# A change to a kernel

A Trainium2 kernel in raw Bass. Each change is traced through the code before it is run; then its result is given, and at the end why.

## The inputs

From the reference program:

~~~python
D_MODEL = 1024
BATCH = 1
SEQ = 256
DEPTH = 1
GRID_W = 64
CTX_LEN = 256
N_MIXERS = 2
N_HEADS = 16
HEAD_DIM = D_MODEL // N_HEADS
NA_MAX_ROWS = 8
NA_COLS = 16
POOL_SIZES = (2, 4, 8, 16)
N_POOL_GROUPS = len(POOL_SIZES)
POOL_GROUP_DIM = D_MODEL // N_POOL_GROUPS
N_EXPERTS = 32
TOP_K = 4
D_EXPERT = D_MODEL
SWIGLU_LIMIT = 7.0
SWIGLU_ALPHA = 1.702
RMS_EPS = 1e-6
N_ATTN_LAYERS = (DEPTH + N_MIXERS - 1) // N_MIXERS
N_POOL_LAYERS = DEPTH // N_MIXERS
kernel_name = 'hybrid_natten_pool_moe_dit'
_drawn_inputs = setup_inputs
def setup_inputs(seed: int = 0) -> dict:
    key = jax.random.key(seed)
    ks = jax.random.split(key, 20)
    f32 = jnp.float32
    D = D_MODEL
    nrm = lambda k, shape, s: jax.random.normal(k, shape, f32) * s
    return {
        'x': nrm(ks[0], (BATCH, SEQ, D), 1.0),
        'c': nrm(ks[1], (BATCH, D), 1.0),
        'ctx': nrm(ks[2], (BATCH, CTX_LEN, D), 1.0),
        'c_ctx': nrm(ks[3], (D,), 1.0),
        'ada_w': nrm(ks[4], (DEPTH, D, 6 * D), 0.5 * D ** -0.5),
        'ada_b': nrm(ks[5], (DEPTH, 6 * D), 0.02),
        'norm_g': 1.0 + nrm(ks[6], (DEPTH, 4, D), 0.05),
        'na_w_qkv': nrm(ks[7], (N_ATTN_LAYERS, D, 3 * D), D ** -0.5),
        'na_w_o': nrm(ks[8], (N_ATTN_LAYERS, D, D), D ** -0.5),
        'na_rpb': nrm(ks[9], (N_ATTN_LAYERS, N_HEADS, 2 * NA_MAX_ROWS - 1, 2 * NA_COLS - 1), 0.1),
        'pool_w': nrm(ks[10], (N_POOL_LAYERS, N_POOL_GROUPS, POOL_GROUP_DIM, POOL_GROUP_DIM), POOL_GROUP_DIM ** -0.5),
        'pool_b': nrm(ks[11], (N_POOL_LAYERS, N_POOL_GROUPS, POOL_GROUP_DIM), 0.02),
        'pool_scale': 1.0 + nrm(ks[12], (N_POOL_LAYERS, D), 0.1),
        'moe_w_router': nrm(ks[13], (DEPTH, D, N_EXPERTS), D ** -0.5),
        'moe_b_router': nrm(ks[14], (DEPTH, N_EXPERTS), 0.01),
        'moe_w_up': nrm(ks[15], (DEPTH, N_EXPERTS, D, 2 * D_EXPERT), D ** -0.5),
        'moe_b_up': nrm(ks[16], (DEPTH, N_EXPERTS, 2 * D_EXPERT), 0.02),
        'moe_w_down': nrm(ks[17], (DEPTH, N_EXPERTS, D_EXPERT, D), D_EXPERT ** -0.5),
        'moe_b_down': nrm(ks[18], (DEPTH, N_EXPERTS, D), 0.02),
    }
def setup_inputs(seed=0):
    import zlib
    import numpy as np
    out = dict(_drawn_inputs(seed))
    spreads = {}
    factors = {'na_rpb': 4.332, 'moe_b_up': 8.0, 'moe_b_down': 8.0, 'moe_b_router': 2.778}
    for name, (base, spread) in spreads.items():
        noise = np.random.default_rng([zlib.crc32(name.encode()), seed]).standard_normal(out[name].shape)
        drawn = base * np.exp(spread * noise) if base else spread * noise
        out[name] = __import__('jax').numpy.asarray(drawn.astype(out[name].dtype))
    for name, factor in factors.items():
        out[name] = (out[name] * factor).astype(out[name].dtype)
    return out
~~~

## The kernel

This version passes the check below. Parts that the changes do not touch are left out, as marked.

~~~python
from contextlib import ExitStack
import concourse.bass as bass
import numpy as np
from concourse import mybir
from concourse.alu_op_type import AluOpType as ALU
F32 = mybir.dt.float32
F32R = mybir.dt.float32r
BF16 = mybir.dt.bfloat16
I32 = mybir.dt.int32
ACT = mybir.ActivationFunctionType
AX = mybir.AxisListType
P = 128
D = 1024
TOK = 256
CTX = 256
KC = D // P
HEADS, HD = 16, 64
GRID_W, ROWS, WIN = 64, 4, 16
RPB_ROWS, RPB_COLS = 15, 31
# ... lines 20 to 35 left out
HALF = 512
RING = 12
ADA0, KK, VV, ADA1, WO = 0, 12, 16, 20, 28
# ... lines 39 to 44 left out
Q_BANK = 4
PER, UPS = 6, 4
BUFS = 9
RING_PAIR = {0: 6, 1: 8, 2: 4, 5: 10, 6: 0, 7: 2}
BIAS_SLOTS, BIAS_ROWS = 10, 6
SUMS_AT = 5
def build(nc, x, c, ctx_in, c_ctx, ada_w, ada_b, norm_g, w_qkv, w_o, rpb, w_router, b_router,
          w_up, b_up, w_down, b_down, out):
    with ExitStack() as st:
        def sb(name, shape, dt=F32):
# ... lines 55 to 61 left out
        bank = [pair[i // 2][:, i % 2, :] for i in range(8)]
        ring_low = also("ring_low", [P, RING, 2048])
# ... lines 64 to 70 left out
        hT_low = hT_low_mem[:, :].rearrange("p (k t) -> p k t", k=KC)
# ... lines 72 to 75 left out
        kT = kT_mem[:, :].rearrange("p (k t) -> p k t", k=KC)
# ... lines 77 to 107 left out
        h_high = [m.rearrange("p (k t) -> p k t", k=2) for m in (mod_high[0], mod_high[1], mod_high[2], mod_high[3][:, :])]
# ... lines 109 to 124 left out
        w_high = [pT_high[:, :], gain_high]
        ident = sb("ident", [P, P])
        ones = sb("ones", [P, P])
        before = sb("before", [P, P])
# ... lines 129 to 149 left out
        xe = hT_mem[:, 0:HALF]
# ... lines 151 to 155 left out
        rT, count, first = tables[0:E, 0:TOK], tables[0:E, 259:260], tables[0:E, 260:261]
        classes = tables[0:E, 264:266]
        heavy, small_one, my_turn, twice, over, done = (tables[0:E, a:a + 1] for a in range(264, 270))
        middle_turn, heavy_lead, chosen_turn, upto, left, small_lead, at_half = (tables[0:E, a:a + 1] for a in range(272, 279))
# ... lines 160 to 165 left out
        zeros = sb("zeros", [1, P + HALF], BF16)
# ... lines 167 to 177 left out
        ring_free = sem("ring_free")
        split_step, x_split, ctx_high, ctx_split = sem("split_step"), sem("x_split"), sem("ctx_high"), sem("ctx_split")
        w_split, split_used = sem("w_split"), sem("split_used")
# ... lines 181 to 195 left out
        sums_done, v_zero, w_rounded = sem("sums_done"), sem("v_zero"), sem("w_rounded")
        ssq_ready, ms_ready, rstd_ready = sem("ssq_ready"), sem("ms_ready"), sem("rstd_ready")
        mod_ready, tr_done, tr_act = sem("mod_ready"), sem("tr_done"), sem("tr_act")
        proj_done, proj_act, proj_dve = sem("proj_done"), sem("proj_act"), sem("proj_dve")
# ... lines 200 to 225 left out
        def chunk_here(eng, n):
            twice = any(n % RING in chunks for chunks in ADA0_CHUNKS)
            eng.wait_ge(slot_in[n % RING], 16 * (n // RING + 1 + twice))
        def expert_chunk_here(eng, p, j):
            eng.wait_ge(expert_in[j], p * 16 + 16)
        def slot_of(n):
            return (n + 8) % RING
        def tiles(b):
            rows = HALF_SLOTS if isinstance(b, int) and b < FIXED and PLACE_OF[b] in HALVES else SLOTS
            return P // rows, rows, D * rows // P
        def expert_chunk(p, j):
            i = (PER * p + j) % BUFS
            if i == 3:
                return kT_mem[:, :]
            if i == 4:
                return tokens[:, :, :].rearrange("p a d -> p (a d)")
            if i == 8:
# ... lines 243 to 252 stand in the diff
            return (QQ[s // 2] if s < KC else KK + (s - KC) // 2)
        def step_columns(s):
            return slot_of(step_chunk(s)), slice(D * (s % 2), D * (s % 2) + D)
        def token_rows(src):
            return src[0].rearrange("(t p) d -> p t d", p=P)
        def by_row(t):
# ... lines 259 to 261 left out
        def sums_past(n):
            return SUMS.index(n) + 1
        def group_of(n):
            return (tuple(range(ADA1, ADA1 + KC)), ADA2)[0 if n < ADA1 + KC else 1]
        def two_rows(b):
            return by_row(q_mem[:, HALF * b:HALF * b + HALF])
# ... lines 268 to 273 left out
        def wpair(n, i):
            return ring[:, slot_of(n + i // 2), D * (i % 2):D * (i % 2) + D]
        def load_bias(eng, h):
            s = h % BIAS_SLOTS
            for half in range(2):
                first = (h * RPB_ROWS + 5 - half) * RPB_COLS + 15 - (GRID_W - 1)
                src = bass.AP(rpb.tensor, first, [[1, GRID_W], [RPB_COLS, BIAS_ROWS], [1, GRID_W]])
                dst = bias[64 * half:64 * half + 64, s, :]
                eng.dma_start(dst.rearrange("p (i c) -> p i c", i=BIAS_ROWS), src).then_inc(in_bias[s], 16)
        def number_of_blocks(eng):
            eng.wait_ge(tables_ready, 1)
            return eng.value_load(total_i[0:1, 0:1], min_val=FIXED + 1, max_val=FIXED + 1 + MAX_EXTRA)
        LAST_BANKS = ((6, 7), (0, 1))
# ... lines 287 to 306 stand in the diff
                    return ada_k[ADA2.index(n), :, 4096:6144]
                return wo_2k[n - WO, :, :, :]
            def load_modulation(x, i):
                n = ADA0_CHUNKS[x][i]
                rows = ada_w[0].rearrange("(i k p) n -> i p k n", p=P, k=4)[i]
                for kind in range(2):
                    c0 = D * kind + TOK * x
                    sp.dma_start(wpair(n, kind).rearrange("p (k c) -> p k c", k=4), rows[:, :, c0:c0 + TOK]).then_inc(slot_in[n % RING], 16)
            def load(n):
                if n in ADA2:
                    chain = group_of(n - RING)
                    sp.wait_ge(sums_done, sums_past(chain[chain.index(n - RING) + 1]))
                elif n >= RING:
                    sp.wait_ge(ring_free, n - RING + 1)
# ... lines 321 to 327 stand in the diff
                load_modulation(x_, 0)
                load_modulation(x_, 1)
                load(QQ[x_])
            sp.dma_start(tokens[:, 2:4, :], token_rows(ctx_in)).then_inc(in_ctx, 16)
            load_modulation(3, 0)
            load_modulation(3, 1)
            load(QQ[3])
            for n in range(KK, ADA1 + 4):
                load(n)
            sp.wait_ge(tr_done, 8)
            for i, n in enumerate((32, 33, 24, 34, 25, 35, 44, 26, 36, 27, 37, 28, 38, 29, 30, 31)):
                load(n)
                if i < BIAS_SLOTS:
                    load_bias(sp, i)
            up_2k = w_up[0].rearrange("e (j p k) n -> e j p (k n)", p=P, k=2)
            down_4k = w_down[0].rearrange("e (j p k) n -> e j p (k n)", p=P, k=4)
            def load_chunk(e, j, p):
                src = (up_2k[bass.ds(e, 1), j] if j < UPS else down_4k[bass.ds(e, 1), j - UPS])
                sp.dma_start(expert_chunk(p, j), src.rearrange("a p n -> (a p) n")).then_inc(expert_in[j], 16)
            def load_expert(e, p, chunks=range(PER)):
                for j in chunks:
                    sp.wait_ge(ring_free, EXP + PER * p + j - BUFS + 1)
                    sp.wait_ge(expert_in[j], 16 * p)
                    load_chunk(e, j, p)
            def spread(g):
                sp.wait_ge(mod_rows_ready, g + 1)
                for j in range(4):
                    row = mod[2 * g + j // 2][:, HALF * (j % 2):HALF * (j % 2) + HALF]
                    for q in range(4):
                        sp.dma_start(row[32 * q:32 * q + 32, :], mod_rows[g][32 * j:32 * j + 32, :]).then_inc(in_mod[g], 16)
                for j in range(2):
                    at = 32 * j if g else 64 + 32 * j
                    sp.dma_start(ada_rows[KC * g + 4 * j:KC * g + 4 * j + 4, :],
                                 mod_rows[g][at:at + 1, :].rearrange("a (m p) -> a m p", p=P)).then_inc(in_rows, 16)
            def rest_of_bias(h):
                sp.wait_ge(bias_used, 2 * ((h - BIAS_SLOTS) // 2 + 1))
# ... lines 364 to 381 stand in the diff
            sp.wait_ge(bias_used, DUOS)
            load_chunk(0, 4, 0)
            sp.wait_ge(bup_split, 1)
            load_chunk(0, 5, 0)
            for j in range(2):
                sp.wait_ge(ring_free, ADA1 + 2 * j + 2)
                sp.wait_ge(expert_in[j], 16)
                load_chunk(SECOND, j, 1)
            sp.wait_ge(h2_ready, 2)
            sp.wait_ge(expert_in[2], 16)
            load_chunk(SECOND, 2, 1)
            load_expert(SECOND, 1, range(3, PER))
            sp.wait_ge(tables_ready, 1)
            for p in range(2, FIXED_PLACES):
                b = PLACE_OF.index(p)
                load_expert(sp.value_load(whose_i[0:1, b:b + 1], min_val=0, max_val=E - 1), p)
            last_block = number_of_blocks(sp)
            with sp.Fori(FIXED, last_block) as b:
                e = sp.value_load(whose_i[0:1, bass.ds(b, 1)], min_val=0, max_val=E - 1)
                for j in range(PER - 1):
                    sp.wait_ge(ring_free, b * PER + (EXP + PER * (FIXED_PLACES - FIXED - 1) + j + 1))
                    if j != UPS - 1:
                        load_chunk(e, j, FIXED_PLACES)
                        continue
                    for half, landed in enumerate((expert_in[j], last_up_in)):
                        n = slice(2 * D * half, 2 * D * half + 2 * D)
                        rows = up_2k[bass.ds(e, 1), j].rearrange("a p n -> (a p) n")
                        sp.dma_start(expert_chunk(FIXED_PLACES, j)[:, n], rows[:, n]).then_inc(landed, 16)
                sp.wait_ge(ring_free, b * PER + (EXP + PER * (FIXED_PLACES - FIXED - 1) + PER))
                for half, landed in enumerate((expert_in[PER - 1], last_in)):
                    n = slice(2 * D * half, 2 * D * half + 2 * D)
                    rows = down_4k[bass.ds(e, 1), 1].rearrange("a p n -> (a p) n")
                    sp.dma_start(expert_chunk(FIXED_PLACES, PER - 1)[:, n], rows[:, n]).then_inc(landed, 16)
            for t in range(2):
                for i in range(2):
                    h = slice(HALF * i, HALF * i + HALF)
                    sp.wait_ge(fin_ready, 2 * t + (i + 1))
                    sp.dma_start(out[0][P * t:P * t + P, h], tmp[:, t, h]).then_inc(out_done, 16)
            sp.wait_ge(out_done, 64)
        @block.gpsimd
        def _(pool):
# ... lines 423 to 443 left out
            def powers(k, cols):
                pool.wait_ge(ms_ready, k + 1)
                g.tensor_tensor(rstd[:, k, 0:cols], ms[:, k, 0:cols], neghalf[:, 0:1].to_broadcast([P, cols]),
                                ALU.pow).then_inc(rstd_ready, 1)
            pool.wait_ge(adab_zero, 1)
            b0 = ada_b[0][0:2 * D].rearrange("(s x j n) -> s j x n", s=2, x=4, j=2)
            for r in range(2):
                for kind in range(2):
                    at = r + 64 * kind
                    pool.dma_start(adab[at:at + 33:32, 0, :].rearrange("j (x n) -> j x n", x=4), b0[kind]).then_inc(in_adab, 16)
# ... lines 454 to 478 left out
            for j in range(4):
                pool.wait_ge(ctx_high, j + 1)
                g.tensor_tensor(hT_low[:, 2 * j:2 * j + 2, TOK:2 * TOK], hT[:, 2 * j:2 * j + 2, TOK:2 * TOK],
                                h_high[j][:, :, TOK:2 * TOK], ALU.subtract).then_inc(ctx_split, 1)
            pool.wait_ge(rowsT_done, 4)
            for g_, j, i in ((0, 0, 1), (0, 1, 1), (1, 0, 2), (1, 1, 2), (1, 2, 3), (1, 3, 3)):
                h = slice(HALF * (j % 2), HALF * (j % 2) + HALF)
                pool.dma_start(gain_rows[32 * j:32 * j + 32, g_, :],
                               norm_g[0][i:i + 1, h].to_broadcast([32, HALF])).then_inc(in_gain, 16)
# ... lines 488 to 495 left out
            for m in range(DUOS):
# ... lines 497 to 507 left out
        def _(sc):
# ... lines 509 to 513 left out
            def squares(t):
                s.activation(kT_mem[:, D * t:D * t + D], tokens[:, t, :], ACT.Square,
# ... lines 516 to 523 left out
            s.activation(gcol[:, :], bank[1][:, 2 * KC:4 * KC], ACT.Copy).then_inc(gcol_ready, 1)
            s.activation(condT[:, :, 0:2], bank[1][:, 0:2 * KC].rearrange("p (r k) -> p k r", r=2),
                         ACT.Copy).then_inc(cond_ready, 1)
            def take_tokens(i):
                sc.wait_ge(tr_done, i + 1)
                t, k0 = i // 2, 4 * (i % 2)
                s.activation(hT[:, k0:k0 + 4, P * t:P * t + P], bank[TR_BANK[i]][:, :].rearrange("p (k t) -> p k t", k=4),
                             ACT.Copy).then_inc(tr_act, 1)
            def modulate_odd(part, chunks):
                for k in chunks:
                    h = hT[:, k, TOK * part:TOK * part + TOK]
                    s.activation(h, h, ACT.Identity, bias=hcol[:, ada_row(k), ada_group(k), part:part + 1],
                                 scale=scol[:, ada_row(k), ada_group(k), part:part + 1]).then_inc(mod_act, 1)
# ... lines 537 to 541 left out
            s.activation(v_mem[:, :], ones[:, 0:1].to_broadcast([P, 4 * D]), ACT.Copy, scale=0.0).then_inc(v_zero, 1)
            sc.wait_ge(v_zero, 1)
            sc.dma_start(v_mem[0:1, :], ada_b[0][2 * D:6 * D].rearrange("(a n) -> a n", a=1)).then_inc(in_adab_rest, 16)
# ... lines 545 to 555 left out
            modulate_odd(1, range(1, KC, 2))
            for b in range(0, KC // 2, 2):
                sc.wait_ge(proj_done, b + 1)
                s.activation(two_rows(b), backwards(q_bank(b)), ACT.Copy, scale=HD ** -0.5).then_inc(proj_act, 1)
            def round_weights(s_):
                chunk_here(sc, step_chunk(s_))
# ... lines 562 to 578 stand in the diff
                    sc.wait_ge(pT_done, m - 1)
                for j in range(2):
                    s.activation(probs[2 * (m % 2) + j], pair[m % 2][:, j, :], ACT.Exp, bias=nmax[:, m % 2, j:j + 1],
                                 accum_out=psum_p[:, m % 2, j:j + 1]).then_inc(exp_ready, 1)
            def take_probsT(m):
                sc.wait_ge(pT_done, m + 1)
                if m >= 2:
                    sc.wait_ge(o_done, m - 1)
                a = 2 * (m % 2)
# ... lines 588 to 594 stand in the diff
            def take_exp_gate(t):
                sc.wait_ge(exp_gate_in, t + 1)
                s.activation(small[:, 8 + t, :], small[:, t, :], ACT.Exp, bias=nmax[:, 0, t:t + 1]).then_inc(exp_gate, 1)
            def take_x1T(t, half):
                i = 2 * t + half
                sc.wait_ge(x1T_done, i + 1)
                s.activation(x1T[:, 4 * half:4 * half + 4, P * t:P * t + P], bank[i][:, :].rearrange("p (k t) -> p k t", k=4),
                             ACT.Copy).then_inc(x1T_ready, 1)
            def take_part_logit(t):
                sc.wait_ge(part_logit_done, t + 1)
                s.activation(part_logit[:, t, :], bank[4 + 2 * t][:, 0:P], ACT.Copy).then_inc(part_logit_ready, 1)
            sc.wait_ge(s_done, DUOS)
# ... lines 607 to 611 left out
            for t in range(2):
                if t == 1:
                    sc.wait_ge(ssq_ready, 7)
                for i in range(2):
                    if (t, i) != (1, 1):
                        sc.wait_ge(wo_done, 2 * t + i + 1)
                    else:
                        sc.wait_ge(ring_free, EXP)
                    s.activation(junk[:, HALF * i:HALF * i + HALF], bank[4 + 2 * t + i][:, :], ACT.Square,
                                 accum_out=ssq2[:, t, i:i + 1]).then_inc(ssq_ready, 1)
                if t == 1:
                    for half in range(2):
                        take_x1T(0, half)
# ... lines 625 to 628 left out
            for half in range(2):
                take_x1T(1, half)
# ... lines 631 to 633 left out
            def take_xe(b):
                sc.wait_ge(gather_done, b + 1)
                s.activation(xe, bank[3][:, :], ACT.Copy).then_inc(xe_ready, 1)
            def take_xT(b):
                sc.wait_ge(xeT_done, b + 1)
                s.activation(xT, bank[3][:, :].rearrange("p (j s) -> p j s", j=4), ACT.Copy).then_inc(xT_ready, 1)
            take_xe(0)
            sc.wait_ge(gT_done, 1)
            s.activation(gT, bank[7][0:E, 0:TOK], ACT.Copy).then_inc(gT_ready, 1)
            take_xT(0)
            sc.wait_ge(rT_done, 1)
            s.activation(rT, bank[7][0:E, 0:TOK], ACT.Copy).then_inc(rT_ready, 1)
            def block_step(b, is_first=False, xT_first=True):
# ... lines 647 to 650 left out
                s.activation(comb_gates, bank[4][:, 0:TOK], ACT.Copy, accum_out=gate_slot[:, :]).then_inc(slot_gates, 1)
# ... lines 652 to 655 left out
                s.activation(aT[:, 2:4, :], bank[4][:, 0:TOK].rearrange("p (j s) -> p j s", j=2),
                             ACT.Copy).then_inc(aT_act, 1)
# ... lines 658 to 663 left out
                s.activation(y_high, bank[2][:, :], ACT.Copy, scale=gate_slot[:, 0:1]).then_inc(y_ready, 1)
# ... lines 665 to 681 left out
        def _(ve):
# ... lines 683 to 696 left out
            def make_turns():
# ... lines 698 to 700 left out
                turns = {0: 0, 1: 1} | {p: 2 + i for i, p in enumerate(list(TWICE) + middles + list(HALVES))}
# ... lines 702 to 720 left out
            def mean_squares(k, src, cols):
                d.tensor_scalar(ms[:, k, 0:cols], src, 1.0 / D, EPS, ALU.mult, ALU.add).then_inc(ms_ready, 1)
            def begin_norm(part):
                ve.wait_ge(ssq_ready, 2 * part + 2)
                mean_squares(part, ssq[:, 2 * part:2 * part + 2], 2)
            def norm_tokens(part):
                ve.wait_ge(rstd_ready, part + 1)
                for t in range(2 * part, 2 * part + 2):
                    d.tensor_scalar(tokens[:, t, :], tokens[:, t, :], rstd[:, part, t % 2:t % 2 + 1], None,
                                    ALU.mult).then_inc(mod_ready, 1)
            def sum_rows(i):
                n = SUMS[i]
                chain = group_of(n)
                k = chain.index(n)
                chunk_here(ve, n)
                if k == 0:
                    ve.wait_ge(in_adab_rest, 16)
                    at = 0 if n == ADA1 else 2 * D
                    so_far = v_mem[:, at:at + 2 * D]
                else:
                    ve.wait_ge(sums_done, sums_past(chain[k - 1]))
                    so_far = wchunk(chain[k - 1])
                d.scalar_tensor_tensor(wchunk(n), wchunk(n), condT[:, k, 0:1], so_far, ALU.mult, ALU.add).then_inc(sums_done, 1)
            def add_rows(x_):
                n = slice(P * x_, P * x_ + P)
                ve.wait_ge(ring_free, ADA0_FREED[x_])
                ve.wait_ge(in_adab, 64)
                d.tensor_tensor(adab[:, 0, n], bank[x_ % 2][:, n], adab[:, 0, n], ALU.add).then_inc(rows_ready, 1)
            def take_columns(x_):
                n = slice(P * x_, P * x_ + P)
# ... lines 751 to 753 left out
                cols = bank[2 + x_ % 2][:, n].rearrange("p (j s) -> p j s", j=4)
                gains = gcol[:, 2 * x_:2 * x_ + 2]
                for part in range(2):
                    d.scalar_tensor_tensor(scol[:, x_, :, part], cols[:, 2:4, part], 1.0, gains, ALU.add, ALU.mult).then_inc(cols_ready, 1)
                    d.tensor_copy(hcol[:, x_, :, part], cols[:, 0:2, part]).then_inc(cols_ready, 1)
                ve.wait_ge(cols_ready, 4 * x_ + 4)
            def modulate_even(part, chunks):
                for k in chunks:
                    h = hT[:, k, TOK * part:TOK * part + TOK]
                    d.tensor_scalar(h, h, scol[:, ada_row(k), ada_group(k), part:part + 1],
                                    hcol[:, ada_row(k), ada_group(k), part:part + 1], ALU.mult, ALU.add).then_inc(mod_dve, 1)
            def split_x(j):
# ... lines 766 to 768 left out
                step(d.tensor_copy(h_high[j][:, :, 0:TOK], h))
                d.tensor_tensor(hT_low[:, 2 * j:2 * j + 2, 0:TOK], h, h_high[j][:, :, 0:TOK], ALU.subtract).then_inc(x_split, 1)
            def high_ctx(j):
                ve.wait_ge(mod_dve, 4 + j + 1)
                ve.wait_ge(mod_act, 4 + j + 1)
                d.tensor_copy(h_high[j][:, :, TOK:2 * TOK], hT[:, 2 * j:2 * j + 2, TOK:2 * TOK]).then_inc(ctx_high, 1)
            def split_weights(s):
                if s % 2 == 0:
                    chunk_here(ve, step_chunk(s))
                if s >= 2:
                    ve.wait_ge(split_used, s - 1)
                slot, cols = step_columns(s)
                w = ring[:, slot, cols]
                if s < KC + 2:
                    step(d.tensor_copy(w_high[s % 2], w))
                else:
                    ve.wait_ge(w_rounded, s - KC - 1)
                d.tensor_tensor(ring_low[:, slot, cols], w, w_high[s % 2], ALU.subtract).then_inc(w_split, 1)
            def take_queries():
# ... lines 788 to 800 stand in the diff
            begin_norm(0)
            norm_tokens(0)
            add_rows(0)
            ve.wait_ge(c_T, 1)
            split_weights(0)
# ... lines 806 to 808 left out
            split_weights(1)
            split_weights(2)
# ... lines 811 to 813 left out
            split_weights(3)
            split_weights(4)
# ... lines 816 to 819 left out
            split_weights(5)
            norm_tokens(1)
            split_weights(6)
# ... lines 823 to 826 left out
            split_weights(7)
# ... lines 828 to 830 left out
            split_weights(8)
            for j in range(1, 4):
                high_ctx(j)
            take_queries()
            for k in range(1, KC):
                split_weights(8 + k)
# ... lines 837 to 848 stand in the diff
                    ve.wait_ge(gain_ones, 1)
                ve.wait_ge(bc_done, g + 1)
                if g == 0:
                    ins = d.tensor_tensor(mod_rows[0], bank[7][:, :], gain_rows[:, 0, :], ALU.mult)
                else:
                    ins = d.scalar_tensor_tensor(mod_rows[1], bank[7][:, :], one_more[:, 0:1], gain_rows[:, 1, :],
                                                 ALU.add, ALU.mult)
                ins.then_inc(mod_rows_ready, 1)
            def scores(m):
                p, t = m // 2, m % 2
                ve.wait_ge(s_done, m + 1)
                if t == 0:
                    ve.wait_ge(bias_ready, 2 * p + 2)
                sl, b0 = pair[m % 2][:, :, 0:256], 2 * p % BIAS_SLOTS
                d.tensor_tensor(sl, sl, bias[:, b0:b0 + 2, 2 * GRID_W * (1 - t):2 * GRID_W * (1 - t) + 256], ALU.add).then_inc(bias_used, 1)
                ve.wait_ge(bias_used, m + 1)
                if m >= 2:
                    ve.wait_ge(exp_ready, 2 * m - 2)
                d.tensor_reduce(nmax[:, m % 2, :], pair[m % 2][:, :, :], AX.X, ALU.max, negate=True).then_inc(max_ready, 1)
            def invert(m):
                ve.wait_ge(exp_ready, 2 * m + 2)
                if m >= 2:
                    ve.wait_ge(prob_ready, 2 * m - 2)
                d.reciprocal(rinv[:, m % 2, :], psum_p[:, m % 2, :]).then_inc(sum_inv, 1)
# ... lines 873 to 882 stand in the diff
                    make_mod_rows(BC_AT.index(m - 1))
            invert(DUOS - 1)
            take_o(HEADS // 2 - 2)
            take_o(HEADS // 2 - 1)
            def scale_router():
# ... lines 888 to 916 left out
            for t in range(2):
                for i in range(2):
                    ve.wait_ge(ssq_ready, 5 + 3 * t + i)
                    h = slice(HALF * i, HALF * i + HALF)
# ... lines 921 to 989 left out
            step(d.scalar_tensor_tensor(left, done, -float(SLOTS), count, ALU.mult, ALU.add))
            step(d.tensor_scalar(more[:, 0:1], left, 0.0, None, ALU.is_gt))
            step(d.scalar_tensor_tensor(more[:, 1:2], left, float(SLOTS), more[:, 0:1], ALU.is_gt, ALU.add))
            step(d.scalar_tensor_tensor(more[:, 2:3], left, float(2 * SLOTS), more[:, 1:2], ALU.is_gt, ALU.add))
            d.scalar_tensor_tensor(over, left, float(3 * SLOTS), more[:, 2:3], ALU.is_gt, ALU.add).then_inc(over_ready, 1)
# ... lines 995 to 1016 left out
            def add_part(t, b, is_first=False, banks=(6, 7)):
                ve.wait_ge(part_done, b * 4 + (2 * t + 2))
                for n in range(2):
                    dst = acc[:, t, HALF * n:HALF * n + HALF]
                    if is_first:
                        d.tensor_copy(dst, bank[banks[n]][:, :]).then_inc(acc_done, 1 + (4 if (t, n) == (0, 0) else 0))
                    else:
                        d.tensor_tensor(dst, dst, bank[banks[n]][:, :], ALU.add).then_inc(acc_done, 1)
# ... lines 1025 to 1066 left out
            def finish(t):
                ve.wait_ge(gated, t + 1)
                ve.wait_ge(rstd_ready, 7 + t)
                for i in range(2):
                    h = slice(HALF * i, HALF * i + HALF)
# ... lines 1072 to 1081 left out
        def _(pe):
            mm, tr = nc.tensor.matmul, nc.tensor.transpose
            def idle_products(dst, count):
                for _ in range(count):
                    mm(dst[:, 0:P], ident[:, :], ident[:, :], start=True, stop=True)
# ... lines 1087 to 1101 left out
            def ada_block(x_, halves=range(2)):
                for i in halves:
                    n = ADA0_CHUNKS[x_][i]
                    chunk_here(pe, n)
                    for k in range(4 * i, 4 * i + 4):
                        for j in range(4):
                            c0 = D * (j // 2) + TOK * (k % 4) + P * (j % 2)
                            last = mm(bank[x_ % 2][32 * j:32 * j + 32, P * x_:P * x_ + P], condT[:, k, :],
                                      wchunk(n)[:, c0:c0 + P], start=k == 0, stop=k == KC - 1)
                    last.then_inc(ring_free, 1)
            def turn_columns(x_):
                pe.wait_ge(rows_ready, x_ + 1)
                n = slice(P * x_, P * x_ + P)
                tr(bank[2 + x_ % 2][:, n], adab[:, 0, n], ident[:, :]).then_inc(rowsT_done, 1)
            def sum_partitions(n):
                for j in range(4):
                    last = mm(bank[7][32 * j:32 * j + 32, :], ones[:, 0:32], wchunk(n)[:, HALF * j:HALF * j + HALF],
# ... lines 1119 to 1128 left out
            def parts_of(s):
                k = s % KC
                pe.wait_ge(w_split, s + 1)
                if s < KC:
                    pe.wait_ge(x_split, k // 2 + 1)
                elif s < 2 * KC:
                    pe.wait_ge(ctx_split, k // 2 + 1)
                slot, cols = step_columns(s)
                w_parts = ring_low[:, slot, cols], w_high[s % 2], w_high[s % 2]
                h_parts = h_high[k // 2][:, k % 2, :], h_high[k // 2][:, k % 2, :], hT_low[:, k, :]
                return list(enumerate(zip(w_parts, h_parts)))
            def query_step(k, tiles=range(KC)):
                parts = parts_of(k)
                if k == 0:
                    pe.wait_ge(tr_act, 4)
                    for b in range(KC // 2):
                        mm(q_bank(b), zeros[:, 0:P], zeros[:, P:P + HALF], start=True, stop=False)
                for i in tiles:
                    for part, (w, h) in parts:
                        last = mm(q_bank(i // 2)[:, TOK * (i % 2):TOK * (i % 2) + TOK], w[:, P * i:P * i + P], h[:, 0:TOK],
                                  start=False, stop=False)
                        if part == 0 and i == KC - 1 and k % 2 == 1:
                            last.then_inc(ring_free, 1)
                    if i == KC - 1:
                        last.then_inc(split_used, 1)
                    if k == KC - 1 and i % 2 == 1:
                        mm(q_bank(i // 2), zeros[:, 0:P], zeros[:, P:P + HALF], start=False, stop=True).then_inc(proj_done, 1)
# ... lines 1156 to 1165 left out
            query_step(4)
            ada_block(3)
            query_step(5, (0, 1))
            turn_columns(3)
            query_step(5, range(2, KC))
            for i in range(4, 8):
# ... lines 1172 to 1193 stand in the diff
                    if i == 7:
# ... lines 1195 to 1200 stand in the diff
                    pe.wait_ge(exp_ready, 2 * m - 2)
                for j in range(2):
                    p0 = HD * j
                    last = mm(pair[m % 2][:, j, :], qT[p0:p0 + HD, p, P * t:P * t + P], kT[p0:p0 + HD, p, :],
                              start=True, stop=True)
                last.then_inc(s_done, 1)
# ... lines 1207 to 1214 left out
            def mix(m):
                p, t = m // 2, m % 2
                pe.wait_ge(pT_ready, m + 1)
                if t == 0 and p >= 1:
                    pe.wait_ge(o_ready, p)
                for kc in range(4):
                    for j in range(2):
                        h = 2 * p + j
# ... lines 1223 to 1233 stand in the diff
                    score(m + 2)
                if m == BC_AT[0]:
                    pe.wait_ge(sums_done, sums_past(ADA1 + KC - 1))
                    sum_partitions(ADA1 + KC - 1)
                if m == BC_AT[1]:
                    pe.wait_ge(sums_done, sums_past(ADA2[KC - 1]))
# ... lines 1240 to 1243 left out
            transpose_probs(DUOS - 1)
            mix(DUOS - 2)
            mix(DUOS - 1)
            pe.wait_ge(o_ready, HEADS // 2)
            pe.wait_ge(mod_rows_ready, 2)
            for t in range(2):
                for i in range(2):
                    for k in range(KC):
# ... lines 1252 to 1255 left out
                        last = mm(bank[4 + 2 * t + i][:, :], oT[:, k, P * t:P * t + P],
                                  wpair(WO, k)[:, HALF * i:HALF * i + HALF], start=k == 0, stop=k == KC - 1)
                        if t == 1 and i == 1 and k % 2 == 1:
                            last.then_inc(ring_free, 1)
# ... lines 1260 to 1265 left out
            mm(bank[3][:, 0:E], ones[:, :], wr_sum, start=True, stop=True).then_inc(logit0_done, 1)
            for t in range(2):
# ... lines 1268 to 1280 left out
                for half in range(2):
                    pe.wait_ge(x1T_ready, 2 * t + half + 1)
                    for j in range(4):
                        k = 4 * half + j
                        last = mm(bank[4 + 2 * t][32 * j:32 * j + 32, 0:P], wr2[:, k, :], x1T[:, k, P * t:P * t + P],
                                  start=half == 0, stop=half == 1)
                last.then_inc(part_logit_done, 1)
                pe.wait_ge(part_logit_ready, t + 1)
                mm(bank[5 + 2 * t][:, 0:E], part_logit[:, t, :], ident4, start=True, stop=True).then_inc(logit_done, 1)
            mask = small[:, 10:12, :]
            pe.wait_ge(mask_ready, 1)
            mm(bank[0][:, 0:E], before[:, :], mask[:, 0, :], start=True, stop=True)
            mm(bank[0][:, E:2 * E], ones[:, :], mask[:, 0, :], start=True, stop=False)
            idle_products(bank[4], 6)
            pe.wait_ge(mask_ready, 2)
            mm(bank[0][:, E:2 * E], before[:, :], mask[:, 1, :], start=False, stop=True).then_inc(rank_done, 1)
            idle_products(bank[4], 3)
            pe.wait_ge(h2_ready, 2)
            def gather(b, frees=False):
                parts, rows, cols = tiles(b)
                pe.wait_ge(pick_ready, b + 1)
                for t in range(2):
                    for n in range(parts):
                        last = mm(bank[3][rows * n:rows * n + rows, 0:cols], pick[:, t, 0:rows], h2[:, t, cols * n:cols * n + cols],
                                  start=t == 0, stop=t == 1)
                        if (t, n) == (0, 0) and frees:
                            last.then_inc(ring_free, 1)
# ... lines 1308 to 1315 left out
            for t in range(2):
                last = mm(bank[6][0:E, 0:1], mask[:, t, :], ones[:, 0:1], start=t == 0, stop=t == 1)
# ... lines 1318 to 1329 left out
            mm(bank[6][0:E, 8:10], before[0:E, 0:E], classes, start=True, stop=True)
            mm(bank[6][0:E, 10:12], ones[0:E, 0:E], classes, start=True, stop=True).then_inc(heavy_counted, 1)
            def count_extra():
                pe.wait_ge(over_ready, 1)
                mm(bank[6][0:E, 12:13], before[0:E, 0:E], over, start=True, stop=True).then_inc(first_done, 1)
            def make_tables():
                pe.wait_ge(owner_ready, 1)
                pe.wait_ge(rT_ready, 1)
                mm(bank[6][0:1, 64:64 + NCOL], pmod[0:E, 0:1], owner, start=True, stop=True)
                mm(bank[6][0:1, 128:129], over, ones[0:E, 0:1], start=True, stop=True)
                for t in range(2):
                    mm(bank[5][:, NCOL * t:NCOL * t + NCOL], rT[:, P * t:P * t + P], owner, start=True, stop=False)
                    mm(bank[5][:, NCOL * t:NCOL * t + NCOL], ones[0:E, :], base, start=False, stop=True)
                for t in range(2):
                    last = mm(bank[5][:, NCOL * (2 + t):NCOL * (3 + t)], gT[:, P * t:P * t + P], owner, start=True, stop=True)
# ... lines 1345 to 1369 left out
            def block_step(b, p, is_first=False, is_again=False, is_last=True):
                parts, rows, cols = tiles(b)
                def up_out(half, n):
                    out_ = bank[half][rows * n:rows * n + rows, 0:cols]
# ... lines 1374 to 1379 left out
                def up(half, k):
                    w = expert_chunk(p, k // 2)[:, 2 * D * (k % 2):2 * D * (k % 2) + 2 * D]
                    per = KC // parts
# ... lines 1383 to 1387 left out
                def add_bias(half):
                    for n in range(parts):
                        ins = mm(up_out(half, n), bsel[:, 0:rows], up_columns(bup_parts, half, n),
                                 start=not is_first, stop=False)
                        if (half, n) == (0, 0) and not (is_first or is_again):
                            ins.then_inc(ring_free, 1)
# ... lines 1394 to 1396 left out
                def up_chunk(j):
# ... lines 1398 to 1401 left out
                    if is_last:
                        last.then_inc(ring_free, 1)
# ... lines 1404 to 1462 left out
                for k in range(KC):
                    half, j = k // 4, k % 4
# ... lines 1465 to 1469 left out
                    per = KC // parts
# ... lines 1471 to 1475 left out
                    if k == 3 and is_last:
                        last.then_inc(ring_free, 1)
# ... lines 1478 to 1512 left out
~~~

## The check

Each version is built for the chip and then run in the instruction-level simulator with its race detector on. The run must end, and the outputs must be finite and agree with the reference within bounds. A version can fail by a data race, a semaphore race, a deadlock, NaN or inf, wrong values, a read of memory that it has not written, or a refusal by the build. The simulator fills memory that was never written with NaN and refuses most reads of bytes that still belong to an earlier tile. The race detector takes semaphore waits and drains, with what follows from them, as order. Queue order serves between TensorE's matmuls and transposes, except in the row-tile case below; on another engine it does not order a compute instruction's write after an earlier compute instruction's read, whatever the distance. It also counts as data races, when nothing orders them, two engines on one PSUM bank and 32-partition quadrant, reads included; two matmuls from different row tiles of one tiling mode into one bank and quadrant; and two Pool instructions in which different Q7 cores both read or both write the same 16 partitions, the cores being counted from each operand's start partition. A wait on an engine's compute instruction covers its earlier compute instructions. Most reads of SBUF or PSUM bytes last written under another tensor's name are refused, padding included.

## Change 1, to the kernel above

~~~diff
--- before.py
+++ after.py
@@ -243,10 +243,14 @@
                 return late[:, :]
             return ring[:, RING_PAIR[i]:RING_PAIR[i] + 2, :].rearrange("p s n -> p (s n)")
         def proj_here(eng, i):
-            if i % 8 == 7:
+            if i < 2 * KC:
+                at, per = i - KC, KC
+            else:
+                at, per = i - 2 * KC, KC // 2
+            if at % per == per - 1:
                 eng.wait_ge(split_used, i + 1)
             else:
-                eng.wait_ge(proj_done, KC // 2 + i - 8 + 1 - (i - 8) // 8)
+                eng.wait_ge(proj_done, KC // 2 + i - 8 + 1 - (0 if i < 2 * KC else 1 + at // per))
         def q_bank(b):
             return bank[Q_BANK + b][:, :]
         def step_chunk(s):
@@ -287,20 +291,24 @@
         carried_rows = pair[3][:, :, :].rearrange("p a n -> p (a n)")
         TR_BANK = [4, 5, 6, 7, 0, 1, 0, 1]
         DUOS = HEADS
+        EARLY = 2
         MASK_AT = [5 + i for i in range(HEADS - BIAS_SLOTS)]
-        BC_AT = [1, 3]
+        BC_AT = [1, 5]
         block = st.enter_context(nc.Block())
         @block.sync
         def _(sp):
             ada_k = ada_w[0].rearrange("(k p) n -> k p n", p=P)
             qkv_2k = w_qkv[0].rearrange("(j k p) n -> j p k n", p=P, k=2)
+            qkv_4k = w_qkv[0].rearrange("(j k p) n -> j p k n", p=P, k=4)
             wo_2k = w_o[0].rearrange("(j k p) n -> j p k n", p=P, k=2)
             def source(n):
                 if n in QQ:
                     return qkv_2k[QQ.index(n), :, :, 0:D]
+                if n < VV:
+                    return qkv_2k[n - KK, :, :, D:2 * D]
                 if n < ADA1:
-                    what = 1 + (n - KK) // 4
-                    return qkv_2k[(n - KK) % 4, :, :, D * what:D * what + D]
+                    half, k4 = (n - VV) // 2, (n - VV) % 2
+                    return qkv_4k[k4, :, :, 2 * D + HALF * half:2 * D + HALF * half + HALF]
                 if n < WO:
                     return ada_k[n - ADA1, :, 2048:4096]
                 if n in ADA2:
@@ -321,7 +329,7 @@
                 src = source(n)
                 dst = wchunk(n)
                 if len(src.shape) == 3:
-                    dst = dst.rearrange("p (k n) -> p k n", k=2)
+                    dst = dst.rearrange("p (k n) -> p k n", k=src.shape[1])
                 sp.dma_start(dst, src).then_inc(slot_in[n % RING], 16)
             sp.dma_start(tokens[:, 0:2, :], token_rows(x)).then_inc(in_x, 16)
             for x_ in range(3):
@@ -364,18 +372,19 @@
                 load_bias(sp, h)
             sp.wait_ge(sums_done, sums_past(36))
             load_chunk(0, 0, 0)
+            rest_of_bias(10)
+            rest_of_bias(11)
+            sp.wait_ge(sums_done, sums_past(38))
+            load_chunk(0, 1, 0)
+            rest_of_bias(12)
+            rest_of_bias(13)
             sp.wait_ge(sums_done, sums_past(44))
             sp.dma_start(bup, b_up[0]).then_inc(in_bup, 16)
-            load_chunk(0, 1, 0)
-            rest_of_bias(10)
-            rest_of_bias(11)
+            rest_of_bias(14)
+            rest_of_bias(15)
             spread(0)
-            rest_of_bias(12)
-            rest_of_bias(13)
             sp.wait_ge(bc_done, 2)
             load_chunk(0, 2, 0)
-            rest_of_bias(14)
-            rest_of_bias(15)
             spread(1)
             sp.wait_ge(s_done, DUOS)
             load_chunk(0, 3, 0)
@@ -562,17 +571,14 @@
                 sc.wait_ge(split_used, s_ - 1)
                 slot, cols = step_columns(s_)
                 s.activation(w_high[s_ % 2], ring[:, slot, cols], ACT.Copy).then_inc(w_rounded, 1)
-            for s_ in range(KC + 2, 2 * KC + 1):
-                round_weights(s_)
-            for i in range(8, 24, 2):
-                if i == 16:
-                    for s_ in range(2 * KC + 1, 3 * KC):
-                        round_weights(s_)
-                proj_here(sc, i)
-                if i < 16:
-                    s.activation(kT[:, i - 8, :], bank[i % 8][:, :], ACT.Copy).then_inc(proj_act, 1)
-                else:
-                    s.activation(v[:, (i - 16) // 2, 0:HALF], bank[i % 8][:, :], ACT.Copy).then_inc(proj_act, 1)
+            def take_projections(first):
+                for i in range(first, first + (8 if first < 16 else 4), 2):
+                    proj_here(sc, i)
+                    if i < 16:
+                        s.activation(kT[:, i - 8, :], bank[i % 8][:, :], ACT.Copy).then_inc(proj_act, 1)
+                    else:
+                        h = slice(HALF * ((i - 16) // 4), HALF * ((i - 16) // 4) + HALF)
+                        s.activation(v[:, i % 4, h], bank[i % 8][:, :], ACT.Copy).then_inc(proj_act, 1)
             def softmax_exp(m):
                 sc.wait_ge(max_ready, m + 1)
                 if m >= 2:
@@ -588,7 +594,8 @@
                 s.activation(probsT[:, a:a + 2, :, :].rearrange("p u k t -> p (u k t)"),
                              pair[2][:, :, :].rearrange("p u c -> p (u c)"), ACT.Copy).then_inc(pT_ready, 1)
             for m in range(DUOS):
-                softmax_exp(m)
+                if m >= EARLY:
+                    softmax_exp(m)
                 if m >= 1:
                     take_probsT(m - 1)
             take_probsT(DUOS - 1)
@@ -788,13 +795,14 @@
                 for b in range(1, KC // 2, 2):
                     ve.wait_ge(proj_done, b + 1)
                     d.tensor_scalar(two_rows(b), backwards(q_bank(b)), HD ** -0.5, None, ALU.mult).then_inc(proj_dve, 1)
-            def take_projections(what):
-                for i in range(8 * what + 1, 8 * what + 8, 2):
+            def take_projections(first):
+                for i in range(first + 1, first + (8 if first < 16 else 4), 2):
                     proj_here(ve, i)
-                    if what == 1:
+                    if first < 16:
                         d.tensor_copy(kT[:, i - 8, :], bank[i % 8][:, :]).then_inc(proj_dve, 1)
                     else:
-                        d.tensor_copy(v[:, (i - 16) // 2, HALF:D], bank[i % 8][:, :]).then_inc(proj_dve, 1)
+                        h = slice(HALF * ((i - 16) // 4), HALF * ((i - 16) // 4) + HALF)
+                        d.tensor_copy(v[:, i % 4, h], bank[i % 8][:, :]).then_inc(proj_dve, 1)
             def modulate_block(x_):
                 modulate_even(0, (2 * x_,))
                 split_x(x_)
@@ -837,12 +845,17 @@
                 sum_rows(k - 1)
             split_weights(16)
             sum_rows(KC - 1)
-            take_projections(1)
-            for k in range(1, KC):
+            take_projections(8)
+            for k in range(1, 4):
                 split_weights(16 + k)
                 sum_rows(KC + k - 1)
-            sum_rows(2 * KC - 1)
-            take_projections(2)
+            split_weights(20)
+            sum_rows(KC + 3)
+            split_weights(21)
+            take_projections(16)
+            sum_rows(KC + 4)
+            split_weights(22)
+            split_weights(23)
             def make_mod_rows(g):
                 if g == 0:
                     ve.wait_ge(in_gain, 96)
@@ -873,10 +886,19 @@
             def take_o(p):
                 ve.wait_ge(o_done, 2 * p + 2)
                 d.tensor_copy(by_row(oT[:, p, :]), backwards(bank[6][:, 0:TOK])).then_inc(o_ready, 1)
-            for m in range(DUOS):
+            scores(0)
+            sum_rows(KC + 5)
+            scores(1)
+            invert(0)
+            sum_rows(KC + 6)
+            invert(1)
+            take_projections(20)
+            for m in range(EARLY, DUOS):
                 scores(m)
-                if m >= 1:
+                if m > EARLY:
                     invert(m - 1)
+                if m == EARLY:
+                    sum_rows(KC + 7)
                 if m >= 5 and m % 2 == 1:
                     take_o((m - 5) // 2)
                 if m - 1 in BC_AT:
@@ -1172,22 +1194,15 @@
                 transpose_tokens(i)
             query_step(6)
             query_step(7)
-            for s in range(KC, 3 * KC):
-                what, k = s // KC, s % KC
+            for s in range(KC, 2 * KC):
+                k = s % KC
                 parts = parts_of(s)
                 for i in range(8):
-                    if k == 0 and what == 1 and i >= Q_BANK:
+                    if k == 0 and i >= Q_BANK:
                         b = i - Q_BANK
                         pe.wait_ge(proj_act if b % 2 == 0 else proj_dve, b // 2 + 1)
-                    elif k == 0 and what == 2:
-                        pe.wait_ge(proj_act if i % 2 == 0 else proj_dve, 2 + i // 2 + 1)
                     for part, (w, h) in parts:
-                        if what == 1:
-                            out_, left, right = bank[i][:, :], w[:, P * i:P * i + P], h
-                        else:
-                            t, j = i // 2, i % 2
-                            out_, left, right = bank[i][:, :], h[:, P * t:P * t + P], w[:, HALF * j:HALF * j + HALF]
-                        last = mm(out_, left, right,
+                        last = mm(bank[i][:, :], w[:, P * i:P * i + P], h,
                                   start=k == 0 and part == 0, stop=k == KC - 1 and part == 2)
                         if part == 0 and i == 7 and k % 2 == 1:
                             last.then_inc(ring_free, 1)
@@ -1195,6 +1210,27 @@
                         last.then_inc(split_used, 1)
                     elif k == KC - 1:
                         last.then_inc(proj_done, 1)
+            def value_step(s):
+                half, k2 = (s - 2 * KC) // 4, (s - 2 * KC) % 4
+                pe.wait_ge(w_split, s + 1)
+                slot, cols = step_columns(s)
+                w_low, w_up = ring_low[:, slot, cols], w_high[s % 2]
+                for k in (2 * k2, 2 * k2 + 1):
+                    c = slice(HALF * (k % 2), HALF * (k % 2) + HALF)
+                    for t in range(4):
+                        i = 4 * half + t
+                        if k == 0:
+                            pe.wait_ge(proj_act if i % 2 == 0 else proj_dve, 2 + i // 2 + 1)
+                        tok = slice(P * t, P * t + P)
+                        h_up, h_low = h_high[k // 2][:, k % 2, tok], hT_low[:, k, tok]
+                        for part, (w, h) in enumerate(((w_low, h_up), (w_up, h_up), (w_up, h_low))):
+                            last = mm(bank[i][:, :], h, w[:, c], start=k == 0 and part == 0, stop=k == KC - 1 and part == 2)
+                            if part == 0 and t == 3 and s % 2 == 1 and k % 2 == 1:
+                                last.then_inc(ring_free, 1)
+                        if t == 3 and k % 2 == 1:
+                            last.then_inc(split_used, 1)
+                        elif k == KC - 1:
+                            last.then_inc(proj_done, 1)
             def score(m):
                 p, t = m // 2, m % 2
                 if m >= 2:
@@ -1223,11 +1259,18 @@
                         last = mm(bank[6][HD * j:HD * j + HD, P * t:P * t + P], v[:, kc, HD * h:HD * h + HD],
                                   probsT[:, 2 * (m % 2) + j, kc, :], start=kc == 0, stop=kc == 3)
                 last.then_inc(o_done, 1)
-            pe.wait_ge(proj_act, 10)
-            pe.wait_ge(proj_dve, 10)
-            score(0)
-            score(1)
+            for s in range(2 * KC, 2 * KC + 6):
+                value_step(s)
+            pe.wait_ge(proj_act, 8)
+            pe.wait_ge(proj_dve, 8)
+            for m in range(EARLY):
+                score(m)
+            for s in range(2 * KC + 6, 3 * KC):
+                value_step(s)
             for m in range(DUOS):
+                if m == 1:
+                    pe.wait_ge(proj_act, 10)
+                    pe.wait_ge(proj_dve, 10)
                 if m >= 1:
                     transpose_probs(m - 1)
                 if m + 2 < DUOS:
~~~

### Trace

1. The diff, hunk by hunk.
 - `proj_here`: recomputes which of `split_used` and `proj_done` is waited on, and to what count.
 - `EARLY = 2` is added, and `BC_AT` becomes [1, 5].
 - `source`: chunks VV..VV+3 become four-row-block, 512-column pieces through `qkv_4k`.
 - `load`: the destination is rearranged by `src.shape[1]`.
 - Sync queue: `rest_of_bias`, `load_chunk(0, 1, 0)` and `spread` are reordered, with a new wait at `sums_past(38)`.
 - Activation queue: the loops over `round_weights` and the projection copies go; a function `take_projections(first)` is defined.
 - Activation main loop: `softmax_exp(m)` runs only for `m >= EARLY`.
 - Vector queue: `take_projections(first)` is rewritten; `split_weights`, `sum_rows`, `scores` and `invert` are reordered.
 - Tensor queue: the 3·KC loop shrinks to keys; `value_step` is added, with scores 0 and 1 between value steps 21 and 22.

2. `source` for VV..VV+3. For n = 16, 17, 18, 19, (half, k4) is (0,0), (0,1), (1,0), (1,1). The source `qkv_4k[k4, :, :, 2048+512*half : +512]` has shape [128, 4, 512], 2048 elements per partition, the size of a ring slot. Rearranging with k = 4 fits. For `QQ` and `KK` chunks the source is [128, 2, 1024], so k = 2 as before. Closed by `k=src.shape[1]`.

3. `value_step` against that layout. For s = 16: half 0, k2 = 0, chunk KK + 8//2 = 16, columns 0:1024, holding k = 0 and 1 at 512 each. For s = 17: k2 = 1, columns 1024:2048, k = 2, 3. For s = 20: half 1, k2 = 0, chunk 18. The slices `c` at 512·(k % 2) agree. Outputs are `bank[4*half + t]`, 512 fp32 columns, one bank. `split_used` rises once per s, on the odd k, except that it also rises at k = 7, which is odd, so `proj_done` never does in `value_step`. Is that what `proj_here` expects?

4. For i = 16..18, per = 4 and at = 0..2, so `proj_here` waits for `proj_done` >= 4 + i − 8 + 1 − (1 + 0), which is 12 at i = 17. At t = 0..2, k = 7 the test `t == 3 and k % 2 == 1` is false, so the `elif` does give `proj_done`. Step 3's last statement is therefore too strong: only t = 3 gives `split_used`, and t = 0, 1, 2 give `proj_done`. Counts: queries 4, keys 7 gives 11, values half 0 reach 12, 13, 14. For i = 16 the wait is 12, i = 17 is 13 (4 + 17 − 8 + 1 − 1 = 13), i = 18 is 14. For i = 20: at = 4, 4 + 13 − 2 = 15; the fourth increment of the values is 15. For i = 19 the wait is `split_used` 20, given by s = 19. The counts agree.

5. The Activation hunk. The removed lines are
`for s_ in range(KC + 2, 2 * KC + 1): round_weights(s_)` (s = 10..16) and, inside the removed loop at i == 16, `for s_ in range(2 * KC + 1, 3 * KC): round_weights(s_)` (s = 17..23). Together these are 14 calls, each `s.activation(w_high[s_ % 2], ...).then_inc(w_rounded, 1)`. The added lines are `def take_projections(first):` and its body only. Is there a call of `round_weights` elsewhere on this queue?

6. The hunk header reads −562,17 +571,14: three context lines, eight added, three context, which is all 14 lines. The next Activation hunk starts at old 588, new 594, an offset of +6, which is +9 − 3. So nothing is inserted between them, and the unchanged lines between are `softmax_exp` and `take_probsT`, both definitions. The main loop follows: `if m >= EARLY: softmax_exp(m)`, `if m >= 1: take_probsT(m - 1)`. No call of `round_weights`, `take_projections(8)`, `take_projections(16)`, `take_projections(20)`, `softmax_exp(0)` or `softmax_exp(1)` is there. Lines before the definition cannot call it.

7. Could an unprinted line after the main loop supply it? Lines 607 to 611 are left out and unchanged, and follow `sc.wait_ge(s_done, DUOS)`. The old 14 calls already matched the Vector waits exactly: `ve.wait_ge(w_rounded, s - KC - 1)` for s = 10..23 asks for 1..14. In any case a call there would come after the wait for all sixteen scores.

8. The Vector side. `split_weights(8)` and `split_weights(9)` take the `s < KC + 2` branch and need no rounding by the Activation queue. `split_weights(10)` (from `for k in range(1, KC): split_weights(8 + k)` at k = 2) reaches `ve.wait_ge(w_rounded, 1)`. No printed instruction raises `w_rounded` any more, so this wait stays at 0.

9. The effect on the others. The Tensor queue's key step s = 10 calls `parts_of(10)`, which waits `w_split` >= 11; only 10 splits are given. It stops there, before any key sum ends and before any score. The Activation queue skips m = 0 and 1's softmax, then at m = 1 runs `take_probsT(0)` with `sc.wait_ge(pT_done, 1)`, which needs the Tensor queue's `transpose_probs(0)`, behind the stopped key steps. The Vector, Tensor and Activation queues are stuck. The Sync queue stops in turn on `ring_free` or `sums_done`.

10. Could another fault come before? Up to that point the Tensor queue runs the unchanged query steps and key steps 8 and 9, where `bank[i]`, `w` and `h` are the same operands as the old `what == 1` branch. The Vector queue runs unchanged code. The only new access in that time is a load of value chunks in the new layout, into the same slots under the same `ring_free` waits. Nothing reads those chunks yet. The new operands of `value_step` are SBUF tiles of the same kinds as before; no illegal operand is visible.

11. Remaining places, briefly. Even with `w_rounded` supplied, `kT`'s even-numbered tiles and `v`'s would never be written by the Activation queue, and `pe.wait_ge(proj_act, 8)` would stay at 2, the two query copies. `invert(0)` would also wait on `exp_ready` 2 with no `softmax_exp(0)`. Each of these is another wait that is never met.

12. Forecast. The first fault met, on every schedule, is the Vector queue's wait for `w_rounded` >= 1 in `split_weights(10)`, with its incrementing calls deleted from the Activation queue and not put back. The Tensor and Activation queues then wait behind it, so the run is expected not to end. The missing calls in step 11 lead to the same kind of failure, later. No race, unwritten read or refusal is found ahead of it.

Verdict before the run: it deadlocks (chance of passing: 2 in 100).

### Result

The version deadlocked.

~~~text
DeadlockException: Deadlock detected!
simulate(): machine quiescent with 19 timeline(s) still parked — deadlock:
  core 0 I-100: parked on SemWait { wait: SyncWait { sync_type: semaphore, id: 168, ant_name: Some("sums_done"), wait_mode: sem_ge_imm, wait_value: Some(2), wait_reg: None }, receive_overhead_ns: 0 }
  core 0 I-1888: parked on SemWait { wait: SyncWait { sync_type: semaphore, id: 148, ant_name: Some("in_bias0"), wait_mode: sem_ge_imm, wait_value: Some(32), wait_reg: None }, receive_overhead_ns: 35 }
  core 0 I-2035: parked on SemWait { wait: SyncWait { sync_type: semaphore, id: 187, ant_name: Some("pT_done"), wait_mode: sem_ge_imm, wait_value: Some(1), wait_reg: None }, receive_overhead_ns: 8 }
[cut]
~~~

## Trying a fix

Steps 5, 6, 8, 9 and 11 hold: `pT_done` 1 is `take_probsT(0)`; `sums_done` 2 fits a Vector queue halted at `split_weights(10)` after one sum; `in_bias0` 32 is likely downstream. The cut hides `w_rounded`. Activation needs fourteen roundings, three copy groups and two early exponentials restored.

~~~diff
--- before.py
+++ after.py
@@ -594,4 +594,15 @@
                 s.activation(probsT[:, a:a + 2, :, :].rearrange("p u k t -> p (u k t)"),
                              pair[2][:, :, :].rearrange("p u c -> p (u c)"), ACT.Copy).then_inc(pT_ready, 1)
+            for s_ in range(KC + 2, 2 * KC + 1):
+                round_weights(s_)
+            take_projections(8)
+            for s_ in range(2 * KC + 1, 2 * KC + 6):
+                round_weights(s_)
+            take_projections(16)
+            for s_ in range(2 * KC + 6, 3 * KC):
+                round_weights(s_)
+            for m in range(EARLY):
+                softmax_exp(m)
+            take_projections(20)
             for m in range(DUOS):
                 if m >= EARLY:
~~~

`w_rounded` reaches 14 and `proj_act` reaches 6, 8 and 10 as the waits ask. Roundings 17 to 21 precede the first value copies, and 22 and 23 precede the early softmax, so no wait closes a cycle. The main risk is storage: the early exponentials write `probs` while value steps 22 and 23 still read, and the allocation of `probs` is left out. The matching counts make a pass likely. Chance of passing: 83 in 100.

The patched version passed the check.

The run confirms that the patch cures the deadlock and that its order meets the check; it was not run on a chip. The storage risk named in the forecast, `probs` written while value steps 22 and 23 still read, brought no race. The patch adds only calls, whose waits and increments the called functions already hold, and no part of the change is given up. The order among `round_weights(22)`, the early softmaxes and `take_projections(20)` was tested only as one block.

## Why change 1 failed

The rule that decides the case follows from the code, and the printed waits fit it: a wait for at least a count never ends when the increments that are left cannot reach that count. Before the change the loops stood inline on the Activation queue, so their 7 + 7 roundings ran where they were written; the `def take_projections(first):` in their place raises `proj_act` only when it is called, and it holds no `round_weights` call, so calling it alone would leave `w_rounded` at 0.

A chip would hang as well; the Trainium skill's page on debugging hangs names unsatisfiable semaphore waits as a cause.

The trace in hindsight. Steps 5, 6 and 8 decided it: 14 calls gone, no insertion between the printed hunks by their offsets, and the first wait for `w_rounded` 1.

Step 3 is false in "so `proj_done` never does in `value_step`": t = 0, 1, 2 at k = 7 raise it, three per half. Step 4 corrects this, but is itself false in "which is 12 at i = 17": the value is 13, as it says later in the same step.

Step 7 touched left-out lines 607 to 611, but they follow the wait for all scores, so the finding holds. Step 11's further missing calls are real, and the patched version supplies them all.

To carry over. When a change turns a queue's inline loop into a function, look for its calls on that same queue, and for each semaphore the removed lines raised, find who still raises it to each count that a remaining wait asks for, without standing behind that wait.
